# A change to a kernel

A Trainium2 kernel in raw Bass. Each change is traced through the code before it is run; then its result is given, and at the end why.

## The inputs

From the reference program:

~~~python
D_MODEL = 1024
BATCH = 1
SEQ = 512
DEPTH = 1
CHUNK = 64
RET_HEADS = 4
RET_HEAD_DIM = D_MODEL // 8
RET_WIDTH = RET_HEADS * RET_HEAD_DIM
POOL_WINDOWS = (2, 4, 8, 16)
POOL_GROUPS = len(POOL_WINDOWS)
POOL_GROUP_DIM = D_MODEL // 8
POOL_WIDTH = POOL_GROUPS * POOL_GROUP_DIM
MIX_WIDTH = RET_WIDTH + POOL_WIDTH
IN_WIDTH = 4 * RET_WIDTH + POOL_WIDTH
D_FF = ((8 * D_MODEL // 3 + 127) // 128) * 128
CONV_WIDTH = 3
ROPE_BASE = 10000.0
LN_EPS = 1e-5
RMS_EPS = 1e-6
DEEPNORM_ALPHA = (2.0 * DEPTH) ** 0.25
DEEPNORM_BETA = (8.0 * DEPTH) ** -0.25
DEPTH_2 = 2
N_A_LAYERS = max(1, DEPTH_2 // 2)
N_B_LAYERS = DEPTH_2 - N_A_LAYERS
SSM_GROUP = 16
SSM_GROUPS = D_MODEL // SSM_GROUP
SSM_STATE = 64
STEP_MIN = 1e-3
STEP_MAX = 1e-1
N_HEADS = 16
QK_NOPE_DIM = 64
QK_ROPE_DIM = 32
QK_DIM = QK_NOPE_DIM + QK_ROPE_DIM
V_DIM = 64
Q_LORA_RANK = 384
KV_LORA_RANK = 256
ROPE_THETA = 10000.0
Q_BLOCK = 128
D_FF_2 = -(-8 * D_MODEL // (3 * 256)) * 256
EPS = 1e-6
def setup_inputs(seed=0):
    out = dict(first_inputs(seed))
    for name, value in second_inputs(seed + 1).items():
        if name != "x":
            out[name + "_2"] = value
    return out
def setup_inputs(seed=0):
    import zlib
    import numpy as np
    out = dict(_drawn_inputs(seed))
    spreads = {}
    factors = {'conv_b': 8.0,
     'mix_norm_2': 6.412,
     'ffn_norm_2': 2.838,
     'ssm_lambda_re_2': 8.0,
     'ssm_b_re_2': 3.376,
     'ssm_b_im_2': 3.442,
     'ssm_c_re_2': 3.458,
     'ssm_c_im_2': 3.424,
     'kv_in_norm_2': 8.0,
     'mla_kv_a_norm_2': 8.0,
     'mla_k_nope_norm_2': 8.0,
     'mla_k_rope_norm_2': 8.0,
     'mla_q_a_norm_2': 8.0,
     'mla_q_nope_norm_2': 8.0,
     'mla_q_rope_norm_2': 8.0}
    for name, (base, spread) in spreads.items():
        noise = np.random.default_rng([zlib.crc32(name.encode()), seed]).standard_normal(out[name].shape)
        drawn = base * np.exp(spread * noise) if base else spread * noise
        out[name] = jnp.asarray(drawn.astype(out[name].dtype))
    for name, factor in factors.items():
        out[name] = (out[name] * factor).astype(out[name].dtype)
    return out
~~~

## The kernel

This version passes the check below. Parts that the changes do not touch are left out, as marked.

~~~python
from contextlib import ExitStack
import numpy as np
import concourse.bass as bass
from concourse import mybir
F = mybir.dt.float32
R = mybir.dt.float32r
I32 = mybir.dt.int32
ALU = mybir.AluOpType
ACT = mybir.ActivationFunctionType
AX = mybir.AxisListType
P = 128
SEQ, D = 512, 1024
TT = SEQ // P
KT = D // P
# ... lines 15 to 17 left out
GROUPS_2 = ((0, 8), (8, 16), (16, 22))
PAIRS = 4
# ... lines 20 to 25 stand in the diff
CHUNK = 64
ALPHA = 2.0 ** 0.25
RING = 6
LEAD = 4
CW = 1024
G, GK, NS = 64, 16, 64
T = P // GK
NC = SEQ // T
GB = 4
# ... lines 35 to 41 left out
NH, NOPE, ROPE, VD = 16, 64, 32, 64
QK = NOPE + ROPE
HN = 4
HC = NH // HN
# ... lines 46 to 55 left out
XC = 2
# ... lines 57 to 72 left out
def program(nc, x, w_in, w_pool, pool_scale, w_out, ln1_g, ln1_b, w_up, conv_w, conv_b, w_down, ln2_g, ln2_b,
# ... lines 74 to 80 left out
    with ExitStack() as ctx:
        ctx.enter_context(nc.allow_non_contiguous_dma(reason="small parameter tables"))
        base = (nc.sbuf_base + 511) // 512 * 512
# ... lines 84 to 90 left out
        a_hi = fixed("a_hi", [P, KT, SEQ], R)
        a_lo = fixed("a_lo", [P, KT, SEQ], R)
        w_raw = nc.alloc_sbuf_tensor_at("w_raw", [P, RING, CW], F, offset=at_now[0])
        w_lo = fixed("w_lo", [P, RING, CW], R)
        w_hi = fixed("w_hi", [P, RING, CW], R)
# ... lines 96 to 109 left out
        def scratch(name, shape, dt, kb, extra=0):
            size = int(np.prod(shape[1:])) * 4
            off = int(kb * KB) + extra
            assert off + size <= room, (name, off + size, room)
            return nc.alloc_sbuf_tensor_at(name, shape, dt, offset=arena + off)
        h_hi = scratch("h_hi", [P, 8, SEQ], R, 0)
        h_lo = scratch("h_lo", [P, 8, SEQ], R, 16)
        hs_hi = scratch("hs_hi", [P, PAIRS, len(BLOCKS), HALF_T], R, 0)
        hs_lo = scratch("hs_lo", [P, PAIRS, len(BLOCKS), HALF_T], R, 28)
        hs_raw = scratch("hs_raw", [P, PAIRS, len(BLOCKS), HALF_T], F, 28)
        side_raw = scratch("side_raw", [P, 10, CW], F, 56)
        side_lo = scratch("side_lo", [P, 10, CW], R, 56)
# ... lines 122 to 146 left out
        turn = scratch("turn", [P, 3, 6, G], F, 92.75)
# ... lines 148 to 164 left out
        zc = scratch("zc", [P, 3, GB, NC], F, 72)
        zs = scratch("zs", [P, GB, NC], F, 75)
# ... lines 167 to 177 stand in the diff
        sq = xh[:, 0, 0:2 * HALF].rearrange("p (a c) -> p a c", a=2)
        inv_rows = ev[:, 1, :]
        nrm = scratch("nrm", [P, 3, 3, HC, TT * HN], F, 89.5)
# ... lines 181 to 201 left out
        def sem(name):
            return ctx.enter_context(nc.semaphore(name))
        bank_full = [sem(f"bank_full{b}") for b in range(8)]
        bank_free = [sem(f"bank_free{b}") for b in range(8)]
        w_landed = [sem(f"w_landed{b}") for b in range(RING)]
        hi_made = sem("hi_made")
        lo_made = sem("lo_made")
        lo_by_vector = sem("lo_by_vector")
        w_used = sem("w_used")
# ... lines 211 to 216 stand in the diff
        hi_ready = sem("hi_ready")
        lo_ready = sem("lo_ready")
# ... lines 219 to 259 left out
        pool_step = sem("pool_step")
        max_ready = sem("max_ready")
        prob_ready = sem("prob_ready")
        sum_inverse = sem("sum_inverse")
# ... lines 264 to 270 left out
        gain_in = sem("gain_in")
# ... lines 272 to 284 left out
        block = ctx.enter_context(nc.Block())
# ... lines 286 to 293 left out
        bank_no, freed, free_count = {}, [], [0] * 8
        shut_at, shut_count = {}, [0] * 8
        chunks_at = {}
        chunk_src, chunk_done = [], []
        vector_chunks = []
        side_of, fast_groups, ring_loads = {}, [], []
        w_in0, w_out0 = w_in[0], w_out[0]
        def ffn_groups(stage):
# ... lines 302 to 307 stand in the diff
            return xh[:, h // 2, (h % 2) * HALF:(h % 2) * HALF + HALF]
        @block.tensor
        def _(pe):
# ... lines 311 to 326 left out
            def pass_bank():
                freed.append(freed[len(freed) - 8])
# ... lines 329 to 338 left out
            def take_chunk(src, kn, cn, gain=None, by_vector=False, side=None):
                n = len(chunk_src)
                chunk_src.append((src, kn, cn, gain))
                if side is not None:
                    side_of[n] = side
                pe.wait_ge(hi_made, n + 1)
                if by_vector:
                    vector_chunks.append(n)
                    pe.wait_ge(lo_by_vector, len(vector_chunks))
# ... lines 348 to 355 stand in the diff
                chunk_done.append((w_used, n_plain[0]))
            n_plain = [0]
            def three(bank, wh, wl, xh_, xl_, first, last):
# ... lines 359 to 361 left out
            def rows_product(stage, w, ah, al, nk, c0, cn, per, row0=0, wait_k=None, wait_t=None, between=None,
# ... lines 363 to 522 left out
            def first_columns(stage, wup, swap, turn, tile_split_at):
# ... lines 524 to 534 left out
                pe.wait_ge(lo_ready, tile_split_at(1))
                for i, (st_, nm, f, c) in enumerate(names):
# ... lines 537 to 539 left out
                    if i < 2:
                        turn(2 + i)
# ... lines 542 to 560 stand in the diff
                def block_part(name, block, chunk, bank, i, t, first):
                    wh, wl = chunk
                    o = opened[bank][t]
# ... lines 564 to 590 stand in the diff
                        for name, block, weights, bank, reread in order:
                            if reread is not None:
                                pe.wait_ge(chain_read, reads + reread + t + 1)
                            for i in range(2):
                                if t == 0:
                                    chunks[name, i] = block_chunk(weights, i)
                                m, over = block_part(name, block, chunks[name, i], bank, i, t, reread is None)
                                if t and i == 0:
                                    chunk_over(m)
                            if t:
# ... lines 601 to 606 stand in the diff
                        pass_bank()
                        turn(0)
                    if (name, t) == ("m4", 0):
                        turn(1)
# ... lines 611 to 629 stand in the diff
                    fast = is_fast(stage, g)
                    base_split = n_split[0]
                    if g == 0:
                        first_columns(stage, wup, swap, *turner)
                    for f in range(f0, f1):
                        if f >= 2:
                            n_split[0] += 2 if fast and (f - f0) % 2 else 1
                            n_ev[0] += 1
                            low = stage == "f1" and f - f0 >= 2
# ... lines 639 to 655 left out
            def turn_two(turn):
                def after(t, n):
                    if t == 2 and n == 3:
                        turn(0)
                        turn(1)
                return after
# ... lines 662 to 963 left out
            def pair_out(n):
                b = split_bank(("o_t", n))
                for i in range(2):
                    for t in range(TT):
                        pe.wait_ge(*freed[bank_no[("pt", 2 * n + i, t)]])
                for j in range(TT):
                    for i in range(2):
                        m = pe.matmul(b[VD * i:VD * i + VD, j * P:SEQ], v_n[:, j, 2 * n + i, :],
                                      p_ts[i][:, :, :].rearrange("p a c -> p (a c)")[:, j * SEQ:j * SEQ + SEQ - j * P],
                                      start=(j == 0), stop=(j == TT - 1))
                close_bank(("o_t", n), m)
            for n, (q, c) in enumerate(LATENT_ORDER):
# ... lines 976 to 981 left out
                if n == 0:
                    turn_rows("cq_t", lambda t, k: cq[:, t, k * P:k * P + P], QR // P,
                              ready=lambda t: pe.wait_ge(cq_ready, t + 1), through_ev=True)
            pair_split = n_split[0]
            for t in range(TT):
                head_scores(0, t)
            for h in range(NH):
                for t in range(TT):
                    if h + 1 < NH:
                        head_scores(h + 1, t)
                    if t == 1 and h >= 2 and h % 2 == 0:
                        pair_out(h // 2 - 1)
                    if t == 0 and h == 0:
                        head_turn(2)
# ... lines 996 to 1012 stand in the diff
            i = bank_no[name]
            eng.wait_ge(bank_full[i % 8], shut_at[name])
            return ps[:, i % 8, :]
        def release(name, ins):
            sem_, value = freed[bank_no[name]]
            assert sem_ is bank_free[bank_no[name] % 8]
            ins.then_inc(sem_, 1)
            return sem_, value
        def closed(name):
            return bank_full[bank_no[name] % 8], shut_at[name]
# ... lines 1023 to 1065 left out
        def _(pool):
            steps = [0]
            def step(ins):
                ins.then_inc(pool_step, 1)
                steps[0] += 1
                pool.wait_ge(pool_step, steps[0])
# ... lines 1072 to 1091 left out
            def gate_low(n, w, decays, between, round_):
                for b_ in decays:
                    make_decays(b_)
                pool.wait_ge(hi_made, n + 1)
                for i in range(2):
                    c = slice(i * w // 2, (i + 1) * w // 2)
                    pool.wait_ge(zs_ready, round_ + i + 1)
                    low = pool.tensor_tensor(w_lo[:, n % RING, c], w_raw[:, n % RING, c],
                                             w_hi[:, n % RING, c].bitcast(F), ALU.subtract)
                    if i == 0:
                        low.then_inc(half_low, 1)
                        if between is not None:
# ... lines 1104 to 1113 stand in the diff
                    gate_low(n, w, *gate_decays[n - first_gate], GATE_ROUNDS[n - first_gate])
                    continue
                pool.wait_ge(hi_made, n + 1)
# ... lines 1117 to 1132 stand in the diff
                c = slice(i * XC * P, (i + 1) * XC * P)
                if i == 0:
                    sp.dma_start(x_rows[:, :, 0:P], x[0].rearrange("(t p) d -> p t d", p=P)[:, :, 0:P])\
                      .then_inc(x_first, 16)
                    c = slice(P, XC * P)
                sp.dma_start(x_rows[:, :, c], x[0].rearrange("(t p) d -> p t d", p=P)[:, :, c]).then_inc(x_in[i], 16)
            def load_columns(dst, src):
                sp.dma_start(dst, src.rearrange("(k p) -> p k", p=P)).then_inc(c_in, 16)
# ... lines 1141 to 1203 left out
            def next_records(b_):
                if b_ >= 2:
                    sp.wait_ge(*closed(("y", b_ - 2)))
                    load_out_part(sp, b_ - 2 + RECS)
                if b_ + RECS < NB:
                    sp.wait_ge(zs_ready, b_ + 1)
                    load_state_part(sp, b_ + RECS)
            def load_side(k, rows, kns):
                if k:
                    sp.wait_ge(*chunk_done[fast_groups[k - 1][2] + 11])
                for i in range(2):
                    for j, (slot, q) in enumerate((("t3", 0), ("b22", 1))):
# ... lines 1216 to 1221 stand in the diff
                if n not in side_of:
                    sp.dma_start(w_raw[:, n % RING, 0:kn * cn].rearrange("p (k c) -> p k c", k=kn), src)\
# ... lines 1224 to 1231 stand in the diff
                if n == chunks_at[("u", 1, 0)] + 3:
                    stores_landed()
# ... lines 1234 to 1249 left out
        def _(act):
            steps, evs = [0], [0]
            def step(ins):
                ins.then_inc(act_step, 1)
                steps[0] += 1
                act.wait_ge(act_step, steps[0])
            made, limit = [0], [10 ** 6]
            def ahead(count):
                make(count + LEAD)
            def make(count):
                while made[0] < min(count, limit[0], len(chunk_src)):
                    n = made[0]
                    _, kn, cn, gain = chunk_src[n]
# ... lines 1263 to 1276 stand in the diff
                        for k in range(kn):
                            r = w_raw[:, n % RING, k * cn:k * cn + cn]
                            ins = act.activation(r, r, ACT.Copy, scale=gain[:, k:k + 1])
                            if k < kn - 1:
# ... lines 1281 to 1287 stand in the diff
                return full(act, name)
            def split(name, view, hi, lo, scale=1.0):
                act.activation(hi, view(at(name)), ACT.Copy, scale=scale).then_inc(hi_ready, 1)
            def split_ev(name, view, hi, lo):
# ... lines 1292 to 1294 left out
                act.activation(hi, view(ev[:, i % 2, :]), ACT.Copy).then_inc(hi_ready, 1)
                evs[0] += 1
            def split_rows(stage, nk=KT, hi=a_hi, lo=a_lo, off=0, splitter=split):
                for t in range(TT):
                    for k in range(0, nk, 4):
                        kn = min(4, nk - k)
                        splitter((stage, t, k // 4), *tile_split(hi, lo, off + k, kn, t))
            def deviation(stage, added, ready, t):
                ahead(chunks_at[added(t)])
                act.wait_ge(*ready(t))
                if t >= 2:
                    act.wait_ge(*closed((stage, t - 2, 1)))
# ... lines 1307 to 1309 left out
            def split_tile(stage, t, dst):
                for k in range(2):
# ... lines 1312 to 1319 stand in the diff
                    if t and chunks:
                        make(chunks + t)
                    if t + 1 < TT:
                        deviation(stage, added, ready, t + 1)
                    split_tile(stage, t, dst)
            def load_gain(i, src):
                act.dma_start(gain_row[i][:, :], src.partition_broadcast(P)).then_inc(gain_in, 16)
            def bank_ready(added):
                return lambda t: freed[bank_no[added(t)]]
            def to_a(t, k):
# ... lines 1330 to 1654 left out
            for h in range(NH):
# ... lines 1656 to 1662 left out
                if h + 1 < NH:
                    exponentials(h + 1, 2)
                b = full(act, ("pt", h, TT - 1)).rearrange("p (j c) -> p j c", j=TT)
# ... lines 1666 to 1677 stand in the diff
        @block.vector
        def _(v):
            steps, splits, evs, ev_split = [0], [0], [0], []
            pending = []
            def step(ins):
                ins.then_inc(dve_step, 1)
                steps[0] += 1
                v.wait_ge(dve_step, steps[0])
            def go(ins):
                ins.then_inc(dve_step, 1)
                steps[0] += 1
            def settle():
                v.wait_ge(dve_step, steps[0])
# ... lines 1691 to 1773 left out
            def rms_and_split(stage, first, dst, add, gain=None):
                add(0)
                xh_rows(first, 0, gain)
                add(1)
                xh_rows(first, 1, gain)
                add(2)
                split_tile(stage, 0, dst)
                xh_rows(first, 2, gain)
                split_tile(stage, 1, dst)
                add(3)
                xh_rows(first, 3, gain)
                split_tile(stage, 2, dst)
                split_tile(stage, 3, dst)
# ... lines 1787 to 1790 left out
            def add_tile(name, half, t, scale=None):
                b = full(v, (*name, t))
                o = x_rows[:, t, half * HALF:half * HALF + HALF]
                if scale is None:
                    ins = v.tensor_tensor(o, b, o, ALU.add)
                else:
                    ins = v.scalar_tensor_tensor(o, o, scale, b, ALU.mult, ALU.add)
                last[t] = release((*name, t), ins)
            def add_rows(name, half, scale=None):
                for t in range(TT):
                    add_tile(name, half, t, scale)
# ... lines 1802 to 2115 left out
                    split_ev(("f1", "val", f), lambda b, e: v.tensor_tensor(e, b, gconv[:, f % 2, :], ALU.mult),
                          *row_split(h_hi, h_lo, f - f0))
# ... lines 2118 to 2269 left out
            def add_block(k, name, t, r, c, op, wait=None, last_of=None):
# ... lines 2271 to 2273 left out
                if wait is not None:
                    v.wait_ge(chain_read, 6 * k + wait + t + 1)
# ... lines 2276 to 2279 left out
            def add_m7(k, t):
                add_block(k, "m7", t, 1, 0, ALU.add).then_inc(block_added, 1)
                add_block(k, "m7", t, 1, 1, ALU.subtract, wait=4, last_of="chain")
# ... lines 2283 to 2291 stand in the diff
                    add_block(k, "m6", t, 0, 1, ALU.subtract).then_inc(chain_read, 1)
                for t in range(2):
                    add_block(k, "m5", t, 1, 1, ALU.add).then_inc(chain_read, 1)
            def add_m3(k):
                return [add_block(k, "m3", t, 0, 1, ALU.add, wait=2, last_of="second") for t in range(2)]
# ... lines 2297 to 2303 left out
            def add_last_fast(stage):
                k = n_fast[0] - 1
                def add(t):
                    if t == 0:
                        last[0:2] = add_m3(k)
                    if t >= 2:
                        add_m7(k, t - 2)
                        last[t] = add_m4(k, t - 2)
                return add
# ... lines 2313 to 2445 left out
            for h in range(NH):
                pair = h // 2 - 1 if h >= 2 and h % 2 == 0 else None
                for t in range(TT):
# ... lines 2449 to 2452 left out
                    for tt in ((0, 1) if t == 1 else (t,)):
                        if pair is not None and tt == 0:
                            v.wait_ge(*closed(("o_t", pair)))
# ... lines 2456 to 2462 left out
                    if t == 1:
                        if h + 2 < NH and h % 2 == 0:
# ... lines 2465 to 2475 stand in the diff
                add(t)
_INS = ['x', 'w_in', 'w_pool', 'pool_scale', 'w_out', 'ln1_g', 'ln1_b', 'w_up', 'conv_w', 'conv_b', 'w_down',
        'ln2_g', 'ln2_b', 'positions_2', 'mix_norm_2', 'ffn_norm_2', 'ffn_w_gate_up_2', 'ffn_w_down_2',
# ... lines 2479 to 2482 left out
def kernel(**inputs):
# ... lines 2484 to 2489 left out
    for name, a in given.items():
        arrays[f"in_{name}_dram"] = a
        args.append(nc.dram_tensor(f"in_{name}_dram", a.shape, mybir.dt.from_np(a.dtype), kind="ExternalInput").ap())
    args.append(nc.dram_tensor("out_dram", (1, SEQ, D), F, kind="ExternalOutput").ap())
# ... lines 2494 to 2496 left out
~~~

## The check

Each version is built for the chip and then run in the instruction-level simulator with its race detector on. The run must end, and the outputs must be finite and agree with the reference within bounds. A version can fail by a data race, a semaphore race, a deadlock, NaN or inf, wrong values, a read of memory that it has not written, or a refusal by the build. The simulator fills memory that was never written with NaN and refuses most reads of bytes that still belong to an earlier tile.

## Change 1, to the kernel above

~~~diff
--- before.py
+++ after.py
@@ -20,6 +20,7 @@
 BLOCKS = {"a11": 0, "a12": 1, "a22": 2, "s1": 3, "s2": 4, "n4": 5, "s3": 6}
 SIDE = {"t2": 0, "t1": 2, "t3": 4, "b22": 6, "t4": 8}
 SUMS = {("t1", 0): 1, ("t2", 0): 2, ("t3", 0): 3, ("t1", 1): 4, ("t2", 1): 5, ("t3", 1): 6, ("t4", 0): 7, ("t4", 1): 8}
+SUMS_O = {("t1", 0): 1, ("t3", 0): 2, ("t2", 0): 3, ("t1", 1): 4, ("t3", 1): 5, ("t2", 1): 6, ("t4", 0): 7, ("t4", 1): 8}
 HALF_T = SEQ // 2
 HALF = 512
 RH, POOLG = 4, 4
@@ -167,11 +168,20 @@
         r8_c = scratch("r8_c", [P, 2, GB, NC], F, 80)
         zs_sw = scratch("zs_sw", [P, GB * NC], F, 84)
         y_c = scratch("y_c", [P, 2, T // 2, P], F, 76)
-        gain_row = [scratch("gain_row0", [P, D], F, 70), scratch("gain_row1", [P, D], F, 40)]
+        gain_row = [scratch("gain_row0", [P, D], F, 70), scratch("gain_row1", [P, D], F, 40),
+                    scratch("gain_row2", [P, D], F, 60)]
         sig = scratch("sig", [P, TT, HALF], F, 68)
         q_n = scratch("q_n", [P, TT, NH, QK], F, 0)
         v_n = scratch("v_n", [P, TT, NH, VD], F, 24)
         k_n = scratch("k_n", [P, TT, NH, NOPE], F, 40)
+        q_part = scratch("q_part", [P, TT, NH * QK], F, 0)
+        q_part_r = scratch("q_part_r", [P, TT, NH * QK], R, 0)
+        v_part = scratch("v_part", [P, TT, NH * VD], F, 24)
+        v_part_r = scratch("v_part_r", [P, TT, NH * VD], R, 24)
+        k_part = scratch("k_part", [P, TT, NH * NOPE], F, 40)
+        k_part_r = scratch("k_part_r", [P, TT, NH * NOPE], R, 40)
+        spots = [[scratch(f"spot{i}_{nm}", [P, TT, HALF_T], dt, kb) for nm, dt in (("f", F), ("r", R))]
+                 for i, kb in enumerate((68, 92, 104.25, 108.25))]
         lk_t = scratch("lk_t", [QK, KDEEP, SEQ], F, 56)
         ckv = scratch("ckv", [P, TT, KVR + ROPE], F, 64)
         cq = scratch("cq", [P, TT, QR], F, 68.5)
@@ -211,6 +221,10 @@
         side_landed = [sem(f"side_landed{i}") for i in range(4)]
         weights_summed = sem("weights_summed")
         tokens_summed = sem("tokens_summed")
+        pairs_blocked = sem("pairs_blocked")
+        last_summed = sem("last_summed")
+        last_high = sem("last_high")
+        last_blocked = sem("last_blocked")
         chain_read = sem("chain_read")
         block_added = sem("block_added")
         ev_ready = sem("ev_ready")
@@ -302,6 +316,26 @@
             return GROUPS if stage == "f1" else GROUPS_2
         def is_fast(stage, g):
             return stage != "f1"
+        def group_of(n):
+            return max((k for k, group in enumerate(fast_groups) if group[2] <= n), default=None)
+        def o_spot(kind, i, s, dt):
+            part = lambda a, b, c: (a, b)[dt is R][:, :, c:c + HALF_T]
+            ring = (w_raw, w_lo)[dt is R]
+            if kind in ("t3", "b22"):
+                return spots[2 * (kind == "b22") + i][dt is R][:, :, :]
+            if i == 0 and kind in ("t2", "t1"):
+                return ring[:, (s + (4 if kind == "t2" else 5)) % RING, :].rearrange("p (t c) -> p t c", t=TT)
+            if kind == "t4":
+                return part(q_part, q_part_r, (3 + i) * HALF_T)
+            return part(k_part, k_part_r, 0 if kind == "t1" else HALF_T)
+        def side_view(n, dt, w, kn):
+            kind, i = side_of[n]
+            k = group_of(n)
+            if fast_groups[k][0] == "w_o":
+                a = o_spot(kind, i, fast_groups[k][2], dt)
+                return a if kn is None else [a[:, 2 * kk:2 * kk + 2, :] for kk in range(kn)]
+            a = (side_raw, side_lo)[dt is R][:, SIDE[kind] + i, 0:w]
+            return a if kn is None else [a[:, kk * HALF:kk * HALF + HALF] for kk in range(kn)]
         def rows_of(w, k0, kn, c0, cn):
             return w[k0 * P:(k0 + kn) * P, c0:c0 + cn].rearrange("(k p) c -> p k c", p=P)
         def pool_out(h):
@@ -348,8 +382,9 @@
                 else:
                     pe.wait_ge(lo_made, n + 1 - len(vector_chunks))
                 hi = w_hi[:, n % RING, 0:kn * cn].rearrange("p (k c) -> p k c", k=kn)
-                lo = w_lo[:, n % RING, 0:kn * cn] if side is None else side_lo[:, side, 0:kn * cn]
-                return hi, lo.rearrange("p (k c) -> p k c", k=kn)
+                if side is None:
+                    return hi, w_lo[:, n % RING, 0:kn * cn].rearrange("p (k c) -> p k c", k=kn)
+                return hi, side_view(n, R, kn * cn, kn)
             def chunk_over(ins):
                 ins.then_inc(w_used, 1)
                 n_plain[0] += 1
@@ -542,19 +577,15 @@
                 pe.wait_ge(lo_ready, tile_split_at(3))
                 for i, (st_, nm, f, c) in enumerate(names):
                     chunk_done.append(close_bank((st_, nm, f), half_of(i, 1)))
-            def fast_rows(stage, g, w, f0, f1, base, turn=None):
-                kns = (2, (f1 - f0) // 2 - 2)
-                def rows(q, i, half):
-                    return w[(f0 + 4 * i) * P:(f0 + 4 * i + 2 * kns[i]) * P, half * HALF:half * HALF + HALF]\
-                        .rearrange("(k q p) c -> q p k c", q=2, p=P)[q]
+            def block_products(stage, g, rows, kns, part, ready):
                 reads = 6 * len(fast_groups)
                 fast_groups.append((stage, g, len(chunk_src), rows, kns))
-                opened = {}
+                opened, first_chunks = {}, {}
                 def block_chunk(weights, i):
                     src = {"b11": (0, 0), "b21": (1, 0)}.get(weights)
                     if src:
                         return take_chunk(rows(src[0], i, src[1]), kns[i], HALF)
-                    return take_chunk(None, kns[i], HALF, side=SIDE[weights] + i)
+                    return take_chunk(None, kns[i], HALF, side=(weights, i))
                 def open_pair(bank):
                     if bank not in opened:
                         opened[bank] = [open_bank((stage, "fast", g, bank, t)) for t in range(2)]
@@ -564,27 +595,41 @@
                     x = slice(t * P, t * P + P)
                     for kk in range(kns[i]):
                         end = i == 1 and kk == kns[i] - 1
-                        ah, al = (a[:, 2 * i + kk, BLOCKS[block], x] for a in (hs_hi, hs_lo))
+                        ah, al = part(block, 2 * i + kk, x)
+                        low = wl[kk] if isinstance(wl, list) else wl[:, kk, :]
                         pe.matmul(o, ah, wh[:, kk, :], start=(first and i == 0 and kk == 0), stop=False,
                                   skip_group_check=not first)
-                        pe.matmul(o, ah, wl[:, kk, :], start=False, stop=False, skip_group_check=not first)
+                        pe.matmul(o, ah, low, start=False, stop=False, skip_group_check=not first)
                         m = pe.matmul(o, al, wh[:, kk, :], start=False, stop=end, skip_group_check=not first)
                     if end:
                         bank_no[stage, "fast", g, name, t] = bank_no[stage, "fast", g, bank, t]
                         return m, close_bank((stage, "fast", g, name, t), m)
                     return m, None
-                def product(name, block, weights, bank, ready, reread=None):
+                def half_product(name, block, weights, bank, i, reread=None):
+                    chunk = block_chunk(weights, i)
+                    ready(name, 2 * i + kns[i] - 1)
+                    for t in range(2):
+                        if reread is not None and i == 0:
+                            pe.wait_ge(chain_read, reads + reread + t + 1)
+                        m, over = block_part(name, block, chunk, bank, i, t, reread is None)
+                    if i == 0:
+                        chunk_over(m)
+                    else:
+                        chunk_done.append(over)
+                def product(name, block, weights, bank, reread=None):
                     open_pair(bank)
                     for i in range(2):
-                        chunk = block_chunk(weights, i)
-                        pe.wait_ge(lo_ready, base + 3 * (2 * i + kns[i] - 1) + ready)
-                        for t in range(2):
-                            if reread is not None and i == 0:
-                                pe.wait_ge(chain_read, reads + reread + t + 1)
-                            m, over = block_part(name, block, chunk, bank, i, t, reread is None)
-                        if i == 0:
-                            chunk_over(m)
-                    chunk_done.append(over)
+                        half_product(name, block, weights, bank, i, reread)
+                def first_piece(i, t):
+                    if t == 0:
+                        open_pair("chain")
+                        first_chunks[i] = block_chunk("b11", i)
+                        ready("m1", 2 * i + kns[i] - 1)
+                    m, over = block_part("m1", "a11", first_chunks[i], "chain", i, t, True)
+                    if t and i == 0:
+                        chunk_over(m)
+                    elif t:
+                        chunk_done.append(over)
                 def by_tile(order, after=None):
                     chunks = {}
                     for t in range(2):
@@ -601,6 +646,18 @@
                                 chunk_done.append(over)
                             if after:
                                 after(name, t)
+                return open_pair, product, half_product, first_piece, by_tile
+            def fast_rows(stage, g, w, f0, f1, base, turn=None):
+                kns = (2, (f1 - f0) // 2 - 2)
+                count = {"m1": 1, "m2": 2}
+                def rows(q, i, half):
+                    return w[(f0 + 4 * i) * P:(f0 + 4 * i + 2 * kns[i]) * P, half * HALF:half * HALF + HALF]\
+                        .rearrange("(k q p) c -> q p k c", q=2, p=P)[q]
+                def part(block, j, x):
+                    return (a[:, j, BLOCKS[block], x] for a in (hs_hi, hs_lo))
+                def ready(name, j):
+                    pe.wait_ge(lo_ready, base + 3 * j + count.get(name, 3))
+                open_pair, product, _, _, by_tile = block_products(stage, g, rows, kns, part, ready)
                 def turn_between(name, t):
                     if (name, t) == ("m7", 0):
                         pass_bank()
@@ -611,19 +668,41 @@
                     if (name, t) == ("m4", 1):
                         pass_bank()
                         pass_bank()
-                product("m1", "a11", "b11", "chain", 1)
-                product("m2", "a12", "b21", "first", 2)
-                product("m6", "s2", "t2", "chain", 3, reread=0)
-                product("m5", "s1", "t1", "second", 3)
+                product("m1", "a11", "b11", "chain")
+                product("m2", "a12", "b21", "first")
+                product("m6", "s2", "t2", "chain", reread=0)
+                product("m5", "s1", "t1", "second")
                 if g == len(GROUPS_2) - 1:
                     open_pair("third")
                     by_tile([("m3", "n4", "b22", "second", 4)])
                     by_tile([("m7", "s3", "t3", "chain", 2), ("m4", "a22", "t4", "third", None)],
                             turn_between if turn else None)
                     return
-                product("m7", "s3", "t3", "chain", 3, reread=2)
-                product("m3", "n4", "b22", "second", 3, reread=4)
-                product("m4", "a22", "t4", "third", 3)
+                product("m7", "s3", "t3", "chain", reread=2)
+                product("m3", "n4", "b22", "second", reread=4)
+                product("m4", "a22", "t4", "third")
+            def o_products(w):
+                def rows(q, i, half):
+                    return w[4 * i * P:(4 * i + 4) * P, half * HALF:half * HALF + HALF]\
+                        .rearrange("(k q p) c -> q p k c", q=2, p=P)[q]
+                def part(block, j, x):
+                    if block in ("a11", "a12"):
+                        return (a[:, 2 * j + (block == "a12"), x] for a in (a_hi, a_lo))
+                    if block == "a22":
+                        return (a[:, 2 * j + 1, HALF_T + x.start:HALF_T + x.stop] for a in (a_hi, a_lo))
+                    b = BLOCKS[block] - 3
+                    hi = (j + 2 * (j == 3)) * HALF_T
+                    return (q_part_r[:, b, hi + x.start:hi + x.stop],
+                            v_part_r[:, b, j * HALF_T + x.start:j * HALF_T + x.stop])
+                def ready(name, j):
+                    if name in ("m1", "m2"):
+                        pe.wait_ge(lo_ready, pair_split + 2 * j + (1 if name == "m1" else 2))
+                    elif j < PAIRS - 1:
+                        pe.wait_ge(pairs_blocked, j + 1)
+                    else:
+                        pe.wait_ge(pairs_blocked, PAIRS - 1)
+                        pe.wait_ge(last_blocked, 1)
+                return block_products("w_o", 0, rows, (2, 2), part, ready)
             def ffn(stage, wup, wdown, swap, turner, extra=None, after=None):
                 gate0, val0 = swap
                 for g, (f0, f1) in enumerate(ffn_groups(stage)):
@@ -996,17 +1075,44 @@
                     head_probs(h, t)
                     if t == 1 and h and h + 2 < NH:
                         head_turn(h + 2)
+                    if h == NH - 1 and t == 0:
+                        open_pair, product, half_product, first_piece, by_tile = o_products(mla_w_o_2[0])
+                    if h == NH - 1 and t == 1:
+                        first_piece(0, 0)
+                        first_piece(0, 1)
+                    if h == NH - 1 and t >= 2:
+                        first_piece(1, t - 2)
                     if t == TT - 1 and h % 2:
                         inverses(h // 2)
-            rows_product(("w_o", 0), mla_w_o_2[0], a_hi, a_lo, KT, 0, HALF, 2, wait_k=lambda k: pair_split + k + 1,
-                         inside=lambda n: pair_out(NH // 2 - 1) if n == 0 else None)
+            pair_out(NH // 2 - 1)
+            product("m2", "a12", "b21", "first")
+            pass_bank()
+            pass_bank()
+            open_pair("second")
+            for i in range(2):
+                half_product("m6", "s2", "t2", "chain", i, reread=0)
+                half_product("m5", "s1", "t1", "second", i)
             ffn1 = xh_turner("ffn1")
-            rows_by_tile(("w_o", 1), mla_w_o_2[0], a_hi, a_lo, KT, HALF, HALF, 2, after=turn_two(ffn1[0]))
+            def turn_between(name, t):
+                if (name, t) == ("m7", 0):
+                    ffn1[0](0)
+                if (name, t) == ("m4", 0):
+                    pass_bank()
+                    pass_bank()
+                    ffn1[0](1)
+                if (name, t) == ("m4", 1):
+                    pass_bank()
+                    pass_bank()
+            open_pair("third")
+            by_tile([("m3", "n4", "b22", "second", 4)])
+            by_tile([("m7", "s3", "t3", "chain", 2), ("m4", "a22", "t4", "third", None)], turn_between)
             ffn("f3", ffn_w_gate_up_2[1], ffn_w_down_2[1], (0, FF), ffn1)
         def landed(n):
             return w_landed[n % RING], 16 * sum(m not in side_of for m in range(n % RING, n + 1, RING))
-        def side_kind(n):
-            return next((k, side_of[n] - o) for k, o in SIDE.items() if 0 <= side_of[n] - o < 2)
+        def o_group():
+            return next(k for k, group in enumerate(fast_groups) if group[0] == "w_o")
+        def sum_value(k, kind, i):
+            return 8 * k + (SUMS_O if fast_groups[k][0] == "w_o" else SUMS)[kind, i]
         def fast_of(n):
             return next(((k, s) for k, (_, _, s, _, _) in enumerate(fast_groups) if s <= n < s + 14), (None, None))
         def full(eng, name):
@@ -1104,10 +1210,73 @@
                             make_decays(between)
                         pool.wait_ge(half_low, n - first_gate + 1)
                 low.then_inc(lo_made, 1)
+            o_k = o_group()
+            o_s = fast_groups[o_k][2]
+            pair_lo = freed[bank_no[("o_t", 0)]][1] - 1
+            def sum_o_weights(kind, i):
+                b11, b21 = (w_raw[:, (o_s + o + i) % RING, :].rearrange("p (t c) -> p t c", t=TT) for o in (0, 2))
+                t1, t2, t3, t4, b22 = (o_spot(nm, i, o_s, F) for nm in ("t1", "t2", "t3", "t4", "b22"))
+                if kind == "t1":
+                    pool.wait_ge(*landed(o_s + i))
+                    pool.wait_ge(side_landed[2 * i], 16 * (o_k + 1))
+                    if i == 0:
+                        pool.wait_ge(*chunk_done[o_s + 5 - RING])
+                    ins = pool.tensor_tensor(t1, b11, t3, ALU.add)
+                if kind == "t2":
+                    pool.wait_ge(side_landed[2 * i + 1], 16 * (o_k + 1))
+                    pool.wait_ge(weights_summed, sum_value(o_k, "t1", i))
+                    if i == 0:
+                        pool.wait_ge(*chunk_done[o_s + 4 - RING])
+                    ins = pool.tensor_tensor(t2, b22, t1, ALU.add)
+                if kind == "t3":
+                    pool.wait_ge(side_landed[2 * i], 16 * (o_k + 1))
+                    pool.wait_ge(side_landed[2 * i + 1], 16 * (o_k + 1))
+                    pool.wait_ge(weights_summed, sum_value(o_k, "t1", i))
+                    ins = pool.tensor_tensor(t3, t3, b22, ALU.add)
+                if kind == "t4":
+                    pool.wait_ge(*landed(o_s + 2 + i))
+                    pool.wait_ge(weights_summed, sum_value(o_k, "t2", i))
+                    pool.wait_ge(*closed(("qt", 10 if i == 0 else 13)))
+                    ins = pool.tensor_tensor(t4, b21, t2, ALU.add)
+                ins.then_inc(weights_summed, 1)
+            def block_pairs(j):
+                c = slice(j * HALF_T, j * HALF_T + HALF_T)
+                raw = k_part[:, :, c]
+                both = [a[:, 2 * j:2 * j + 2, :].rearrange("p k (r c) -> p (k r) c", r=2).bitcast(F) for a in (a_hi, a_lo)]
+                pool.wait_ge(lo_ready, pair_lo + 2 * j + 2)
+                step(pool.tensor_tensor(raw, both[0], both[1], ALU.add))
+                a11, a21, a12, a22 = (k_part[:, b, c] for b in range(4))
+                s1, s2, n4, s3 = (v_part[:, b, c] for b in range(4))
+                step(pool.tensor_tensor(s1, a21, a22, ALU.subtract))
+                step(pool.tensor_tensor(s3, a11, a21, ALU.subtract))
+                step(pool.tensor_tensor(s2, s1, a11, ALU.subtract))
+                step(pool.tensor_tensor(n4, s2, a12, ALU.add))
+                step(pool.tensor_copy(q_part_r[:, :, c], v_part[:, :, c]))
+                pool.tensor_tensor(v_part_r[:, :, c], v_part[:, :, c], q_part_r[:, :, c].bitcast(F), ALU.subtract)\
+                    .then_inc(pairs_blocked, 1)
+            def o_work(n):
+                if n == 0:
+                    for kind, i in (("t1", 0), ("t3", 0), ("t2", 0)):
+                        sum_o_weights(kind, i)
+                if n == 1:
+                    block_pairs(0)
+                    pool.wait_ge(pairs_blocked, 1)
+                    sum_o_weights("t1", 1)
+                    sum_o_weights("t3", 1)
+                if n == 2:
+                    block_pairs(1)
+                    pool.wait_ge(pairs_blocked, 2)
+                    sum_o_weights("t2", 1)
+                    sum_o_weights("t4", 0)
+                    sum_o_weights("t4", 1)
+                if n == 5:
+                    block_pairs(2)
             for n, (_, kn, cn, _) in enumerate(chunk_src):
                 if n in vector_chunks:
                     continue
                 w = kn * cn
+                if 0 <= n - o_s < 14:
+                    o_work(n - o_s)
                 if n == first_gate:
                     pool.memset(r8_c[:, :, :, 0:1], 0.0).then_inc(decay_made, 1)
                 if n - first_gate in gate_decays:
@@ -1117,16 +1286,18 @@
                 lo, raw = w_lo[:, n % RING, 0:w], w_raw[:, n % RING, 0:w]
                 k, s = fast_of(n)
                 if k is not None:
-                    last_read = ("t1", n - s) if n - s < 2 else ("t4", n % 2 ^ s % 2)
-                    pool.wait_ge(weights_summed, 8 * k + SUMS[last_read])
+                    last_read = ("t1", n - s) if n - s < 2 else ("t4", 1 if k == o_k and n - s > 3 else n % 2 ^ s % 2)
+                    pool.wait_ge(weights_summed, sum_value(k, *last_read))
+                hi = w_hi[:, n % RING, 0:w]
                 if n in side_of:
-                    lo, raw = side_lo[:, side_of[n], 0:w], side_raw[:, side_of[n], 0:w]
-                pool.tensor_tensor(lo, raw, w_hi[:, n % RING, 0:w].bitcast(F), ALU.subtract).then_inc(lo_made, 1)
+                    lo, raw = side_view(n, R, w, None), side_view(n, F, w, None)
+                    if k == o_k:
+                        hi = hi.rearrange("p (t c) -> p t c", t=TT)
+                pool.tensor_tensor(lo, raw, hi.bitcast(F), ALU.subtract).then_inc(lo_made, 1)
                 if n == chunks_at[("q_b", HC - 1, 0)] + 1:
                     pool.wait_ge(trig_ready, 1)
                     for c in range(1, HC):
                         head_group(c)
-                    pool.wait_ge(sum_inverse, HC - 1)
         @block.sync
         def _(sp):
             def load_x(i):
@@ -1216,6 +1387,12 @@
                         sp.dma_start(side_raw[:, SIDE[slot] + i, 0:kns[i] * HALF]
                                      .rearrange("p (k c) -> p k c", k=kns[i]), rows(q, i, 1))\
                           .then_inc(side_landed[2 * i + j], 16)
+            def load_o_side(k, rows):
+                sp.wait_ge(*freed[bank_no["key_rope"]])
+                for i in range(2):
+                    for j, (slot, q) in enumerate((("t3", 0), ("b22", 1))):
+                        sp.dma_start(o_spot(slot, i, 0, F).rearrange("p (k a) c -> p k (a c)", k=2), rows(q, i, 1))\
+                          .then_inc(side_landed[2 * i + j], 16)
             for n, (src, kn, cn, _) in enumerate(chunk_src):
                 if n >= RING:
                     sp.wait_ge(*chunk_done[n - RING])
@@ -1224,8 +1401,10 @@
                       .then_inc(w_landed[n % RING], 16)
                 load_beside(n)
                 for k, group in enumerate(fast_groups):
-                    if n == group[2] - 4:
+                    if n == group[2] - 4 and group[0] != "w_o":
                         load_side(k, group[3], group[4])
+                    if n == group[2] + 3 and group[0] == "w_o":
+                        load_o_side(k, group[3])
                 for f in range(NB):
                     if chunks_at[("s5k", f)] + RING + 1 == n:
                         store_batch(f)
@@ -1263,14 +1442,14 @@
                     w = kn * cn
                     raw = w_raw[:, n % RING, 0:w]
                     if n in side_of:
-                        raw = side_raw[:, side_of[n], 0:w]
+                        raw = side_view(n, F, w, None)
                         k, s = fast_of(n)
                         act.wait_ge(*chunk_done[n - RING])
-                        kind, i = side_kind(n)
+                        kind, i = side_of[n]
                         if kind == "b22":
                             act.wait_ge(side_landed[2 * i + 1], 16 * (k + 1))
                         else:
-                            act.wait_ge(weights_summed, 8 * k + SUMS[kind, i])
+                            act.wait_ge(weights_summed, sum_value(k, kind, i))
                     else:
                         act.wait_ge(*landed(n))
                     if gain is not None:
@@ -1281,7 +1460,10 @@
                                 ins.then_inc(act_step, 1)
                                 steps[0] += 1
                         step(ins)
-                    act.activation(w_hi[:, n % RING, 0:w], raw, ACT.Copy).then_inc(hi_made, 1)
+                    hi = w_hi[:, n % RING, 0:w]
+                    if n in side_of and fast_groups[k][0] == "w_o":
+                        hi = hi.rearrange("p (t c) -> p t c", t=TT)
+                    act.activation(hi, raw, ACT.Copy).then_inc(hi_made, 1)
                     made[0] += 1
             def at(name):
                 ahead(chunks_at[name])
@@ -1312,8 +1494,8 @@
                     split((stage, t, k), *dst(t, k))
             def root_table():
                 step(act.activation(eps_c[:, 3:4], eps_c[:, 1:2], ACT.Sqrt))
-            def rms_and_split(stage, added, ready, dst, chunks=0):
-                ahead(chunks_at[added(0)])
+            def rms_and_split(stage, added, ready, dst, chunks=0, lead=LEAD):
+                make(chunks_at[added(0)] + lead)
                 root_table()
                 deviation(stage, added, ready, 0)
                 for t in range(TT):
@@ -1666,12 +1848,16 @@
                 release(("pt", h, TT - 1), act.activation(turned_probs(h, TT - 1), b, ACT.Copy))
                 if h + 1 < NH:
                     exponentials(h + 1, 3)
+                if h == NH - 4:
+                    make(fast_groups[o_group()][2] + RING)
                 if h % 2:
                     release(("inv", h // 2), act.activation(inv_rows, full(act, ("inv", h // 2)), ACT.Copy))
             pair_rows(NH // 2 - 1)
-            load_gain(1, ffn_norm_2[1])
-            added = lambda t: ("w_o", 1, t)
-            rms_and_split("ffn1", added, bank_ready(added), to_a)
+            act.wait_ge(last_summed, 1)
+            act.activation(q_part_r[:, :, 5 * HALF_T:6 * HALF_T], v_part[:, :, 3 * HALF_T:], ACT.Copy).then_inc(last_high, 1)
+            load_gain(2, ffn_norm_2[1])
+            added = lambda t: ("w_o", "fast", 0, "m3" if t < 2 else "m4", t % 2)
+            rms_and_split("ffn1", added, bank_ready(added), to_a, lead=RING)
             ev0[0] = evs[0]
             ffn("f3", False)
             ahead(len(chunk_src))
@@ -2283,9 +2469,12 @@
             def add_m4(k, t):
                 v.wait_ge(block_added, 2 * k + t + 1)
                 return add_block(k, "m4", t, 1, 0, ALU.add, last_of="third")
-            def add_first(k):
+            def add_m1(k):
                 for t in range(2):
                     add_block(k, "m1", t, 0, 0, ALU.add).then_inc(chain_read, 1)
+            def add_first(k, m1=True):
+                if m1:
+                    add_m1(k)
                 for t in range(2):
                     add_block(k, "m2", t, 0, 0, ALU.add, wait=0, last_of="first")
                 for t in range(2):
@@ -2465,11 +2654,32 @@
                             k_turned(h + 2)
                         if pair is not None:
                             split(("o_t", pair), *row_split(a_hi, a_lo, pair))
+            def block_last():
+                c = slice(3 * HALF_T, 4 * HALF_T)
+                both = [a[:, 6:8, :].rearrange("p k (r c) -> p (k r) c", r=2).bitcast(F) for a in (a_hi, a_lo)]
+                v.wait_ge(lo_ready, splits[0])
+                step(v.tensor_tensor(k_part[:, :, c], both[0], both[1], ALU.add))
+                a11, a21, a12, a22 = (k_part[:, b, c] for b in range(4))
+                s1, s2, n4, s3 = (v_part[:, b, c] for b in range(4))
+                go(v.tensor_tensor(s1, a21, a22, ALU.subtract))
+                go(v.tensor_tensor(s3, a11, a21, ALU.subtract))
+                settle()
+                step(v.tensor_tensor(s2, s1, a11, ALU.subtract))
+                v.tensor_tensor(n4, s2, a12, ALU.add).then_inc(last_summed, 1)
+            def low_last():
+                c = slice(3 * HALF_T, 4 * HALF_T)
+                v.wait_ge(last_high, 1)
+                v.tensor_tensor(v_part_r[:, :, c], v_part[:, :, c], q_part_r[:, :, 5 * HALF_T:6 * HALF_T].bitcast(F),
+                                ALU.subtract).then_inc(last_blocked, 1)
+            add_m1(n_fast[0])
             pair_scaled(NH // 2 - 1)
             split(("o_t", NH // 2 - 1), *row_split(a_hi, a_lo, NH // 2 - 1))
-            add_rows(("w_o", 0), 0)
+            block_last()
+            low_last()
+            add_first(n_fast[0], m1=False)
+            n_fast[0] += 1
             v.wait_ge(gain_in, 32)
-            rms_and_split("ffn1", 3 * TT, to_a, lambda t: add_tile(("w_o", 1), 1, t), gain_row[1])
+            rms_and_split("ffn1", 3 * TT, to_a, add_last_fast("w_o"), gain_row[2])
             swiglu("f3")
             add = add_last_fast("f3")
             for t in range(TT):
~~~

### Trace

1. Diff in order.
 - `SUMS_O`: order of the eight weight sums.
 - Scratch: `gain_row2` at 60 KB; `q_part`, `v_part`, `k_part` alias `q_n`, `v_n`, `k_n`; four 4 KB `spots` at 68, 92, 104.25, 108.25.
 - Four semaphores: `pairs_blocked`, `last_summed`, `last_high`, `last_blocked`.
 - `o_spot`, `side_view`, and `side_of` as tuples.
 - PE: `block_products` factored out; `o_products` replaces both w_o products; `m1` starts inside head 15; new bank passes.
 - Pool: `sum_o_weights`, `block_pairs`, `o_work`; the trailing `sum_inverse` wait goes.
 - SP: `load_o_side`.
 - ACT: 3-D `hi`, `make(...)` at head 12, `last_high`, gain row 2, `lead=RING`.
 - DVE: `add_m1` split out, `block_last`, `low_last`, fast adds.

2. Is the algebra right? `"p k (r c) -> p (k r) c"` gives the order a11, a21, a12, a22, as unpacked. Negate A's second block column, B's second block row and the second output column of Winograd's form: S1 = a21-a22, S2 = S1-a11, S3 = a11-a21, S4 = -n4, T1 = -(b11+b12), T2 = b22+t1, T3 = b12+b22, T4 = b21+t2. Then C12 = -(m1+m6)+m5+m3, C21 = m1+m6+m7+m4, C22 = -(m1+m6+m7)+m5. `add_block` subtracts m6 at (0,1), adds m5 at (1,1), subtracts m7 at (1,1), adds m4 at (1,0). All agree. `BLOCKS[block] - 3` maps s1, s2, n4, s3 to 0..3, the order in which `v_part` is unpacked.

3. Do column ranges collide? `q_part` is 1536 = 6x256 wide: highs j=0..2 use 0..2, t4 uses 3 and 4, and j=3 uses `j + 2` = 5, which ACT writes as `5 * HALF_T:6 * HALF_T`. t1(1) and t2(1) take `k_part` blocks 0 and 1, also the raw areas of `block_pairs(0)` and `(1)`. Pool waits `pairs_blocked` 1 before t1(1), and 2 before t2(1). Raw 2 and 3 are untouched by weights.

4. Are the old head tensors dead? t4(0) covers q columns 768..1024, heads 8 to 10; it waits `("qt", 10)`. t4(1) covers 1024..1280, up to head 13; it waits `("qt", 13)`. `block_pairs(2)` overwrites q heads 5 to 7 and k/v heads 8 to 11, after `pair_lo + 6`, the split of pair 5, which holds heads 10 and 11. The v reads by `pair_out(5)` precede that split.

5. Ring aliasing: with s as the first w_o chunk, b11 is s, s+1; b21 s+2, s+3; then t2(0), t1(0), t2(1), t1(1) at s+4..s+7; b22 s+8, s+9; t3 and t4 s+10..s+13. That is 14, matching `fast_of`. t2(0) and t1(0) live in raw slots s+4 and s+5. Pool waits `chunk_done[o_s-2]` and `[o_s-1]` before writing them. No SP load touches them until s+16 and s+17, which wait chunks s+10 and s+11, later than m6 and m5. `w_raw` is placed at the offset that `w_lo` then takes, so the lows are in place; `sum_value(k, "t4", 1)` holds every side low until all eight sums are done.

6. Sum order: Pool issues t1,t3,t2 for i=0, then t1,t3 for i=1, then t2(1), t4(0), t4(1): values 1..8 exactly as `SUMS_O`. t3 overwrites b12 in place only after t1 has completed. b21's lows wait for t4(0) and t4(1) respectively.

7. Can the early `make` at head 12 lock? It makes highs through s+5. s+4 needs `weights_summed` at 8*o_k+3, produced by `o_work(0)`, which runs before Pool's `hi_made` wait for s. That needs `load_o_side`, issued at n=s+3 after chunk s-3. No need for a later head appears there. Pool then takes `block_pairs(0)` (head 4's pair output), `block_pairs(1)` (head 8), qt 13 (head 11) and `block_pairs(2)` (head 12). PE at head 15 needs lows of s and s+1 and splits of pairs 2 and 6 (`pair_split + 2*j + 1` = +3, +7), issued by head 14. No cycle closes.

8. Last pair: DVE `block_last` increments `last_summed`; ACT writes block 5 and increments `last_high`; DVE `low_last` increments `last_blocked`; PE's j=3 waits it. `add_m1` comes before `pair_scaled`; its PE work precedes `inverses(7)`. ACT reaches the wait after `pair_rows(7)`, so the chain runs forward.

9. Banks from chain = c, c+1 (head 15, t=1): pt c+2, c+3, inverse c+4, o_t c+5, first c+6, c+7; two passes skip chain; second c+10, c+11; third c+12, c+13. If each turn takes two banks, as two splits per tile suggest, turn(0) takes c+14, c+15 on first's banks, passes skip chain, turn(1) takes second's, passes skip third. Chain remains open while m6 and m7 accumulate with start=False, which leaves its bits set. `chain_read` waits (m1, m6, m5) match the 6 per group.

10. Tail cycle? DVE: m3 adds, xh 0, xh 1, then m7/m4 t=0. PE: m7 t0, turn(0), m4 t0, turn(1), m7 t1, m4 t1. ACT's `lead=RING` from about s+8 makes through s+13, needing chunks through s+7, the m6 and m5 products, which need no rms step. `deviation(3)` reaches about s+16, needing s+10, in m7's t=1 pass; PE gets there after turn(1), whose deviation is already done. The exact `chunks_at` entries are set in left-out lines.

11. Does splitting overwrite operands? Tiles 0 and 1 of `a_hi`/`a_lo` are written while m4 t=1 runs. m4 reads a22, columns 256..511; columns 0..255 belong to the finished m1 and m2. turn(2) is issued after m4 t1.

12. `gain_row2` at 60..64 KB lies on `lk_t` and on f3's second t2 slot. Its DMA follows `last_summed`, after all scores; the PE completes matmuls in order, as the Trainium skill states. Later f3 sums are in left-out lines. `load_side` writes 72..88 KB only, beside the spots, after s+11.

13. Unresolved: the spots at 92, 104.25 and 108.25 against left-out scratch, guarded by `freed[bank_no["key_rope"]]` and chunk s-3; the removed `sum_inverse` wait; and the arena limit, checked by `assert off + size <= room`. The PE low operand is now `a[:, 2 * kk:2 * kk + 2, :]`, [P,2,256] against 512 output columns; equal counts, one access pattern, though the builder's shape check is not printed.

14. No printed line yields a failure. The riskiest new access is Pool's reuse of `q_n`/`k_n`/`v_n` during attention; `pool.wait_ge(*closed(("qt", 10 if i == 0 else 13)))` and `lo_ready, pair_lo + 2 * j + 2` close it. The forecast is a pass, with the remaining doubt in spot lifetimes, most plausibly a race.

Verdict before the run: it passes the check (chance of passing: 72 in 100).

### Result

The version passed the check. It also gave the right result on a Trainium2 chip.

## Why change 1 passed

A near version failed with a data race:

~~~text
RaceCondition: Single-core race (core 0)
WRITE(gain_row1_127) without proper synchronization with prior op READ(k_part_136) which is Pool instruction #261, but this WRITE is only synchronized with Pool instructions through #257. The current op is SDMA packets on HWDGE queue of Activation (qActDynamicHW) engines 0,1,2,3,4,5,6,7,8,9,10,11,12,13,14,15 (#12 on engine 0).
Prior Instruction I-10675 :  PL TensorTensor wait:S[pool_step]>=33 out=[dt.float32@v_part_134_set+1280:[[4096, 128], [1, 256]]] in=[dt.float32@v_part_134_set+256:[[4096, 128], [1, 256]], dt.float32@k_part_136_set+256:[[4096, 128], [1, 256]]] op=AluOpType.subtract  update:S[pool_step]++1
[cut]
~~~

From that version to this one (the hunks that bear on the fault; 5 others are left out):

~~~diff
--- before.py
+++ after.py
@@ -169,5 +169,6 @@
         zs_sw = scratch("zs_sw", [P, GB * NC], F, 84)
         y_c = scratch("y_c", [P, 2, T // 2, P], F, 76)
-        gain_row = [scratch("gain_row0", [P, D], F, 70), scratch("gain_row1", [P, D], F, 40)]
+        gain_row = [scratch("gain_row0", [P, D], F, 70), scratch("gain_row1", [P, D], F, 40),
+                    scratch("gain_row2", [P, D], F, 60)]
         sig = scratch("sig", [P, TT, HALF], F, 68)
         q_n = scratch("q_n", [P, TT, NH, QK], F, 0)
@@ -1855,7 +1856,7 @@
             act.wait_ge(last_summed, 1)
             act.activation(q_part_r[:, :, 5 * HALF_T:6 * HALF_T], v_part[:, :, 3 * HALF_T:], ACT.Copy).then_inc(last_high, 1)
-            load_gain(1, ffn_norm_2[1])
+            load_gain(2, ffn_norm_2[1])
             added = lambda t: ("w_o", "fast", 0, "m3" if t < 2 else "m4", t % 2)
-            rms_and_split("ffn1", added, bank_ready(added), to_a)
+            rms_and_split("ffn1", added, bank_ready(added), to_a, lead=RING)
             ev0[0] = evs[0]
             ffn("f3", False)
@@ -2679,5 +2680,5 @@
             n_fast[0] += 1
             v.wait_ge(gain_in, 32)
-            rms_and_split("ffn1", 3 * TT, to_a, add_last_fast("w_o"), gain_row[1])
+            rms_and_split("ffn1", 3 * TT, to_a, add_last_fast("w_o"), gain_row[2])
             swiglu("f3")
             add = add_last_fast("f3")
~~~

The easiest place to break is the home of the second layer's last gain row. `gain_row[1]` sits at 40 KB and is 4 KB per partition, so it covers row 0 of the new `k_part` (also at 40 KB): `a11` of all four row pairs, and row 0 of the weight sums t1(1) and t2(1).

The near version called `load_gain(1, ffn_norm_2[1])`. Its message shows that DMA writing `gain_row1_127`, unordered with Pool's I-10675. That instruction reads `k_part` from element 256 and writes `v_part` from 1280 = 1024 + 256, so it is `s2 = s1 - a11` in `block_pairs(1)`.

The ACT wait just before the load, `act.wait_ge(last_summed, 1)`, does not order them: DVE's `block_last` raises it and waits only for splits, not for `pairs_blocked`. The message gives Pool as ordered through #257, short of #261.

This version keeps the wait and moves the row: `scratch("gain_row2", [P, D], F, 60)`, used by both the load and DVE. 60 to 64 KB lies outside `q_part`, `v_part`, `k_part` (0 to 56 KB) and the spots (from 68 KB). Its earlier holder there is likely `lk_t`, at 56 KB, read by the scores, which ACT has consumed by then.

The rule, from the message: a DMA's write needs a synchronised path from a compute instruction's earlier read of those bytes.

The trace in hindsight. The pass was forecast, but the deciding place got little weight. Step 12 is the one that met it: it placed `gain_row2` at 60 to 64 KB and looked at `lk_t`. It did not say that row 1 would lie on `k_part`, and step 14 named Pool's reuse of `q_n`, `k_n` and `v_n` as the riskiest access instead.



Steps 10 and 13 rest on left-out lines, as they say, and step 12's "after all scores" leans on unprinted `exponentials`. Step 13 left out the spot at 68 KB, which overlaps `ckv` (64 to 68.5 KB) and the start of `cq`. The pass settles the doubts over spot lifetimes, the arena limit and the low operand's shape for this run.

To carry over. When a change gives old scratch bytes new readers on another engine, list every later write into that byte range, DMA loads of small tables included, and check that the wait before each one covers those readers.
